# A change to a kernel

A Trainium2 kernel in raw Bass. Each change is traced through the code before it is run; then its result is given, and at the end why.

## The inputs

From the reference program:

~~~python
D_MODEL = 1024
BATCH = 1
SEQ = 256
DEPTH = 1
CHUNK = 64
POOL_GROUPS = 4
POOL_WINDOWS = (2, 4, 8, 16)
POOL_WIDTH = D_MODEL // 2
POOL_GROUP_DIM = POOL_WIDTH // POOL_GROUPS
SB_HEAD_DIM = 64
SB_HEADS = D_MODEL // 128
SB_WIDTH = SB_HEADS * SB_HEAD_DIM
SB_BLOCK = 128
MEM_LEN = 256
X_HEADS = 4
X_HEAD_DIM = D_MODEL // 16
X_WIDTH = X_HEADS * X_HEAD_DIM
N_BRANCHES = 3
D_FF = -(-8 * D_MODEL // (3 * 256)) * 256
RMS_EPS = 1e-6
IN_WIDTH = POOL_WIDTH + 3 * SB_WIDTH + X_WIDTH + N_BRANCHES * D_MODEL
HEAD_DIM = 64
MOBA_HEADS = 8
MOBA_BLOCK = 256
MOBA_TOPK = 3
DSA_HEADS = 8
DSA_MAX_TOPK = 256
IDX_HEADS = 8
IDX_DIM = 64
N_GROUPS = 4
EXPERTS_PER_GROUP = 8
N_EXPERTS = N_GROUPS * EXPERTS_PER_GROUP
EXPERT_TOPK = 2
EXPERT_FF = 512
DISPATCH_BLOCK = 256
Q_CHUNK = 128
ROPE_THETA = 10000.0
NEG = -1e30
MOBA_WIDTH = MOBA_HEADS * HEAD_DIM
DSA_WIDTH = DSA_HEADS * HEAD_DIM
IDX_SCALE = (IDX_HEADS * IDX_DIM) ** -0.5
IN_COLS = sum(IN_SIZES)
def setup_inputs(seed=0):
    out = dict(first_inputs(seed))
    for name, value in second_inputs(seed + 1).items():
        if name != "x":
            out[name + "_2"] = value
    return out
def setup_inputs(seed=0):
    import zlib
    import numpy as np
    out = dict(_drawn_inputs(seed))
    spreads = {}
    factors = {'pool_scale': 2.792,
     'norm_mem': 6.942,
     'norm_ffn_post': 3.063,
     'g_mix_2': 4.26,
     'g_ffn_2': 4.033,
     'b_group_2': 8.0,
     'b_expert_2': 16.01,
     'g_final_2': 8.093}
    for name, (base, spread) in spreads.items():
        noise = np.random.default_rng([zlib.crc32(name.encode()), seed]).standard_normal(out[name].shape)
        drawn = base * np.exp(spread * noise) if base else spread * noise
        out[name] = __import__('jax').numpy.asarray(drawn.astype(out[name].dtype))
    for name, factor in factors.items():
        out[name] = (out[name] * factor).astype(out[name].dtype)
    return out
~~~

## The kernel

This version passes the check below. Parts that the changes do not touch are left out, as marked.

~~~python
import numpy as np
import concourse.bass as bass
from concourse import mybir
F32 = mybir.dt.float32
F32R = mybir.dt.float32r
I32 = mybir.dt.int32
ACT = mybir.ActivationFunctionType
ALU = mybir.AluOpType
AX = mybir.AxisListType
P = 128
T = 256
TB = T // P
D = 1024
KC = D // P
DH = 64
# ... lines 16 to 18 left out
UNIT = 2048
UC = 256
EPS = 1e-6
NEG = -1e30
# ... lines 23 to 25 left out
GROUPS, PER_GROUP = 4, 8
EXPERTS = GROUPS * PER_GROUP
EFF = 512
SLOTS = 32
CHOICE_WARM = 15
QUAD = 4
WINDOWS = (2, 4, 8, 16)
# ... lines 33 to 40 stand in the diff
def make_table():
    t = np.zeros((P, TABLE_W), np.float32)
    def put(name, value):
        a, b = TABLE[name]
        t[:, a:b] = value
# ... lines 46 to 49 left out
    rot = np.zeros((P, P), np.float32)
    for p in range(P):
        if p % DH < DH // 2:
            rot[p + DH // 2, p] = -1.0
# ... lines 54 to 60 stand in the diff
    put("cos", np.tile(np.cos(ang), (1, 2)))
    put("sin", np.tile(np.sin(ang), (1, 2)))
    put("slot", np.arange(SLOTS)[None, :])
    put("rev", EXPERTS - np.arange(EXPERTS)[None, :])
# ... lines 65 to 67 left out
def make_windows():
    b = np.zeros((P, len(WINDOWS), CAUSAL), np.float32)
    for g, w in enumerate(WINDOWS):
        full = np.zeros((T, T), np.float32)
        for t in range(T):
            lo = max(t + 1 - w, 0)
# ... lines 74 to 78 left out
def unit_plan(a):
    units = []
    def add(name, w, c0, kc=KC, cols=UC, k0=0, **more):
        src = w[k0 * P:(k0 + kc) * P, c0:c0 + cols].rearrange("(c p) n -> p c n", p=P)
        units.append(dict(name=name, src=[(0, cols, src)], kc=kc, cols=cols, **more))
# ... lines 84 to 105 left out
    def add_down(i):
        src = down[i * UC:(i + 1) * UC, :].rearrange("(c p) n -> p c n", p=P)
        units.append(dict(name="down", src=[(0, D, src)], kc=2, cols=D, form="F", i=i))
# ... lines 109 to 115 left out
    src = w2.rearrange("(c p) n -> p c n", p=P)
    units.append(dict(name="kiwi", kc=KC, cols=136, form="K",
                      src=[(0, DH, src[:, :, 3584:3584 + DH]), (DH, 136, src[:, :, 3584:3656])]))
# ... lines 119 to 133 left out
ROPED = ("kiwi", "qi", "kb", "qb", "ka", "qa")
EXP_AND_LN = 6
BY_VECTOR = ("merge", "u", "out", "out2", "q", "k", "xq")
BY_HALF = ()
# ... lines 138 to 234 left out
def layers_kernel(nc, a, table, windows, out):
    units = unit_plan(a)
# ... lines 237 to 241 left out
    at = base
    def put(name, shape, dt):
        nonlocal at
        t = nc.alloc_sbuf_tensor_at(name, shape, dt, offset=at)
        at += -(-4 * int(np.prod(shape[1:])) // 32) * 32
        return t
# ... lines 248 to 259 left out
    o_hi = put("o_hi", [P, 10, T], F32R)
    o_lo = put("o_lo", [P, 10, T], F32R)
    o_end = at
    h_at = at
# ... lines 264 to 273 stand in the diff
    w_route = put("w_route", [P, KC, 36], F32)
    b_route = put("b_route", [P, 36], F32)
    softmax = put("softmax", [P, 16], F32)
    index_w = put("index_w", [P, TB, 8], F32)
    best8 = put("best8", [P, TB, 8], F32)
    passes_i = put("passes_i", [P, 1], I32)
# ... lines 280 to 286 stand in the diff
    where = temp_at
    def temp(name, shape, dt=F32, at_=None):
        nonlocal where
        if at_ is None:
            at_ = where
            where += 4 * int(np.prod(shape[1:]))
            assert where <= temp_end, name
# ... lines 294 to 299 stand in the diff
    k1 = temp("k1", [P, 4, T])
    v1 = temp("v1", [P, TB, 512])
# ... lines 302 to 319 left out
    where = heads_end
# ... lines 321 to 333 left out
    even_w3 = nc.alloc_sbuf_tensor_at("even_w3", [P, KC, EFF], F32, offset=x_at)
    sum_hi2 = nc.alloc_sbuf_tensor_at("sum_hi2", [P, KC, T], F32R, offset=arena_at + 6 * SLOT_B)
    sum_lo2 = nc.alloc_sbuf_tensor_at("sum_lo2", [P, KC, T], F32R, offset=arena_at + 7 * SLOT_B)
    extra_w1 = nc.alloc_sbuf_tensor_at("extra_w1", [P, KC, EFF], F32, offset=o_at)
# ... lines 338 to 344 stand in the diff
    def moe(name, shape, dt=F32, where=None):
        nonlocal mo
        size = -(-4 * int(np.prod(shape[1:])) // 32) * 32
        if where is None:
            where = mo
            mo += size
        assert mo <= split_end, name
        return nc.alloc_sbuf_tensor_at(name, shape, dt, offset=where)
# ... lines 353 to 362 left out
    chosen = moe("chosen", [P, TB, EXPERTS])
# ... lines 364 to 374 left out
    ps = nc.alloc_psum_tensor("ps", [P, 8, 512], F32)
    bank_of, banks_of, bank_before = {}, {}, {}
# ... lines 377 to 390 left out
        bank_of[u], banks_of[u], bank_before[u] = banks[0], banks, [last_in.get(bank) for bank in banks]
        for i, bank in enumerate(banks):
# ... lines 393 to 399 left out
    rope_of = {u: r for r, u in enumerate(u for u, x in enumerate(units) if x["name"] in ROPED)}
# ... lines 401 to 407 left out
    def sem(name):
        return nc.alloc_semaphore(name)
# ... lines 410 to 416 left out
    out_act, out_dve = sem("unit_out_act"), sem("unit_out_dve")
    in_mem, in_rows, in_ident, in_table, in_win, in_mix = (
        sem(f"in_{n}") for n in ("mem", "rows", "ident", "table", "windows", "mix"))
# ... lines 420 to 434 left out
    two_sum, pool_sum, dve_sum = sem("two_branch_sum"), sem("pool_merge_sum"), sem("dve_merge_sum")
    hg_ready, route_T, route_out = sem("hg_ready"), sem("route_T"), sem("route_out")
# ... lines 437 to 448 stand in the diff
    in_route, count_done = sem("in_route"), sem("count_done")
    logit_done, route_sel, rank_done, passes_ready = (sem(n) for n in ("logit_done", "route_sel", "rank_done",
# ... lines 451 to 467 left out
    fin_ready = [sem("final_ready0"), sem("final_ready1")]
    def landings(u):
# ... lines 470 to 481 stand in the diff
            eng.wait_ge(out_act, outs(u, False))
    def kind(k):
        return "sb" if k < 8 else "x" if k < 12 else "moba" if k < 20 else "dsa"
# ... lines 485 to 496 left out
    def piece_ended(eng, m):
        u = piece_list[m][0]
        if m + 1 < len(piece_list) and piece_list[m + 1][0] == u:
            eng.wait_ge(piece_done, m + 1 - sum(v < u for v in piece_at))
        else:
            eng.wait_ge(unit_done, u + 1)
# ... lines 503 to 522 left out
    def _(sp):
        def load(u):
# ... lines 525 to 528 left out
            for c0, c1, src in units[u]["src"]:
                sp.dma_start(dst[:, :, c0:c1], src).then_inc(landed[u % 3], 16)
        for tb in range(TB):
            sp.dma_start(h[:, tb, :], a["x"][0, P * tb:P * tb + P, :]).then_inc(in_x[tb], 16)
        for u in range(2):
            dst = ring[:, u, :].rearrange("p (c n) -> p c n", c=KC // 2)
            for half, landing in enumerate((half_in[u], landed[u])):
                part = slice(2 * half, 2 * half + 2)
                sp.dma_start(dst[:, part, :], units[u]["src"][0][2][:, part, :]).then_inc(landing, 16)
# ... lines 538 to 544 left out
        with sp.Fori(2, NF - 1) as i:
            addresses = [sp.snap(i * UC), sp.snap(i * UC + FF), sp.snap(i * 2 - 2)]
            freed = [sp.snap(i * 3 + (S2 - 3 + j - 2)) for j in range(3)]
            for j in range(3):
                s = (S2 + j) % 3
                sp.wait_ge(lo_ready, freed[j])
                if j < 2:
                    dst = ring[:, s, :].rearrange("p (c n) -> p c n", c=KC)
                    src = up_v[:, :, bass.ds(addresses[j], UC)]
                else:
                    dst = ring[:, s, :].rearrange("p (c n) -> p c n", c=2)
                    src = down_v[:, bass.ds(addresses[j], 2), :]
# ... lines 557 to 560 left out
        def expert_load(e, places, which, landing):
            src = sources[which][:, bass.ds(e, 1), :, :].rearrange("p e c n -> p (e c) n")
            sp.dma_start(places[which], src).then_inc(landing, 16)
        def half_load(which, half):
            n = (KC, KC, 4)[which] // 2
            part = slice(n * half, n * half + n)
# ... lines 567 to 609 left out
        for which in range(3):
# ... lines 611 to 616 left out
        for which in (1, 2):
            expert_load(6, third_w, which, in_third3[which])
        for which in range(3):
# ... lines 620 to 641 left out
    def _(pool):
# ... lines 643 to 650 left out
        def inverse_root_by_block(n):
            event = post_event[n]
            for tb in range(TB):
# ... lines 654 to 666 stand in the diff
            pool.wait_ge(piece_out, m + 1)
            nc.gpsimd.tensor_tensor(total, total, part, ALU.add).then_inc(ended, 1)
# ... lines 669 to 695 left out
    def _(pe):
        mm = nc.tensor.matmul
# ... lines 698 to 701 left out
        def unit(u):
            x = units[u]
            kc, cols, s = x["kc"], x["cols"], u % 3
            hi = w_hi[:, s, 0:kc * cols].rearrange("p (c n) -> p c n", c=kc)
            lo = w_lo[:, s, 0:kc * cols].rearrange("p (c n) -> p c n", c=kc)
# ... lines 707 to 713 left out
            for before in bank_before[u]:
                if before is not None:
                    wait_out(pe, *before)
# ... lines 717 to 720 left out
            dense(x, bank_of[u], hi, lo, part_ready).then_inc(unit_done, 1)
# ... lines 722 to 779 left out
        def dense(x, bank, hi, lo, part_ready=None):
# ... lines 781 to 825 left out
        def triple(i):
            for j in range(3):
# ... lines 828 to 830 left out
                hi = w_hi[:, s, :].rearrange("p (c n) -> p c n", **shape)
                lo = w_lo[:, s, :].rearrange("p (c n) -> p c n", **shape)
# ... lines 833 to 836 left out
                dense(x, 2 * j, hi, lo).then_inc(unit_done, 1)
        after_norm = (first["p"], first["mk"], first["g"], first["kiwi"])
        def row(n):
            pe.wait_ge(root_done, mean_turn[norm_event[n]])
            for tb in range(TB):
                scale = stat[:, norm_event[n], 6 + tb:7 + tb].to_broadcast([P, P])
                last = mm(ps[:, (6, 6, 7, 2)[n], P * tb:P * tb + P], scale, ident, start=True, stop=True)
# ... lines 844 to 850 stand in the diff
                                           src[:, tb, P * c:P * c + P], ident)
            return last
        def turn_over(src, g):
            turn_block(src, g, 0)
            turn_block(src, g, 1).then_inc(norm_T, 1)
        def norm(n):
            if n == 0:
                pe.wait_ge(ones_ready, 1)
                keep_warm(8, 0)
                pe.wait_ge(in_ident, 16)
                pe.wait_ge(in_pre, 16)
                nc.tensor.transpose(ps[:, 7, 0:8], rows[0:8, :], ident[0:8, 0:8]).then_inc(vec_T, 1)
# ... lines 863 to 872 left out
            else:
# ... lines 874 to 876 left out
                nc.tensor.transpose(ps[:, 7, 0:44], rows[:, :], ident[0:44, 0:44]).then_inc(vec_T, 1)
                for g in range(4):
                    turn_over(mem_tok, g)
        def scores(k, lo):
            q, kk, v, p0 = head_in(k)
            if k >= lo + 2:
                pe.wait_ge(mid_ready, k - 1)
            bank = 4 + k % 2
# ... lines 885 to 894 left out
            last.then_inc(z_done, 1)
        def middle(k, lo):
            pe.wait_ge(mid_ready, k + 1)
            if k >= lo + 2:
# ... lines 899 to 908 stand in the diff
                        last = nc.tensor.transpose(m[:, T * mb + P * tb:T * mb + P * tb + P],
                                                   src[:, T * tb + P * mb:T * tb + P * mb + P], ident)
# ... lines 911 to 913 left out
            last.then_inc(mid_done, 1)
        def values(pair, lo):
            k = pair[1]
            pe.wait_ge(right_ready, k + 1)
            if k >= lo + 4:
                pe.wait_ge(pair_out, k // 2 - 1)
# ... lines 920 to 923 left out
            for (_, _, v, _), o, r in both:
# ... lines 925 to 928 left out
                last.then_inc(o_done, 1)
# ... lines 930 to 941 left out
        for step, *arg in plan:
# ... lines 943 to 964 left out
            elif step == "unit":
                u = arg[0]
                if units[u]["name"] == "merge":
                    if units[u]["b"] == 0:
                        pe.wait_ge(*((pool_out, 1) if u < G0 else (pair_out, 10)))
                    else:
                        pe.wait_ge(pair_out, 6 if u < G0 else 14)
# ... lines 972 to 974 left out
            elif step == "pool_window":
# ... lines 976 to 978 left out
                for g in range(4):
                    dst = ps[:, 6, T * g:T * g + T] if g < 2 else ps[:, 7, T * (g - 2):T * (g - 2) + T]
                    col = slice(P * g, P * g + P)
                    mm(dst, p_tok[:, 0, col], win[:, g, 0:T], start=True, stop=False)
# ... lines 983 to 989 stand in the diff
                    dst = ps[:, 6, T * g:T * g + T] if g < 2 else ps[:, 7, T * (g - 2):T * (g - 2) + T]
                    last = mm(dst, pool_w_sb[:, g, :], mixed[:, g, :], start=True, stop=True)
                last.then_inc(pool_p, 1)
            elif step == "heads":
                s_, m_, v_ = arg
                lo = 0 if max(s_ + m_ + v_) < 12 else 12
# ... lines 996 to 1000 left out
                if 12 in s_:
                    pe.wait_ge(rope_done, N_ROPE)
# ... lines 1003 to 1016 left out
            elif step == "rope":
                r, u = arg
                wait_out(pe, u)
# ... lines 1020 to 1027 stand in the diff
                    p0 = DH * (i % 2)
                    q, kk, bank = qi[p0:p0 + DH, i // 2, :], ki[p0:p0 + DH, :], 4 + i % 2
# ... lines 1030 to 1032 left out
                    mm(ps[:, bank, P:CAUSAL], q[:, P:T], kk, start=True, stop=True).then_inc(ix_z, 1)
# ... lines 1034 to 1045 left out
        route_logits(3)
        keep_warm(CHOICE_WARM, 5)
# ... lines 1048 to 1056 stand in the diff
            if not looped:
                pe.wait_ge(n3_ready, 2)
            pe.wait_ge(hot_part, q * 2 + 2)
            for c in range(KC):
# ... lines 1061 to 1085 left out
            def add_to_tokens(e):
# ... lines 1087 to 1092 left out
                for tb in range(TB):
                    for g in range(4):
                        part = slice(SLOTS * g, SLOTS * g + SLOTS)
# ... lines 1096 to 1136 left out
    def _(act):
        chain = [0]
        fn = nc.scalar.activation
        def link(ins):
            chain[0] += 1
            ins.then_inc(act_chain, 1)
            act.wait_ge(act_chain, chain[0])
# ... lines 1144 to 1150 stand in the diff
            r += n
        act.dma_start(pool_w_sb[:, :, :], a["w_pool_mix"][0].rearrange("g c d -> c g d")).then_inc(in_mix, 16)
# ... lines 1153 to 1157 left out
        def split_one(u):
# ... lines 1159 to 1163 left out
            fn(w_hi[:, u % 3, 0:n], ring[:, u % 3, 0:n], ACT.Copy).then_inc(hi_ready, 1)
        def split_ffn(i, j):
# ... lines 1166 to 1171 left out
            fn(w_hi[:, s, :], ring[:, s, :], ACT.Copy).then_inc(hi_ready, 1)
        tokens = {"p": p_tok, "v": v1, "vb": vb, "va": va}
        def evacuate(u):
            x = units[u]
            name, j = x["name"], x.get("j", 0)
            full = ps[:, bank_of[u], :]
# ... lines 1178 to 1190 left out
            if name == "mk":
                fn(mk[:, 2 * j:2 * j + 2, :].rearrange("p a b -> p (a b)"), full, ACT.Copy).then_inc(out_act, 1)
            elif name == "mv":
                fn(mv[:, :, UC * j:UC * j + UC], full.rearrange("p (a b) -> p a b", a=2), ACT.Copy)\
                    .then_inc(out_act, 1)
# ... lines 1196 to 1207 stand in the diff
            for tb in range(TB):
                ready(tb)
                ins = fn(junk[:, :], src[:, tb, :], ACT.Square, accum_out=stat[:, event, tb:tb + 1])
# ... lines 1211 to 1216 left out
        def split_half(u, half):
            part = slice(UNIT // 2 * half, UNIT // 2 * half + UNIT // 2)
            act.wait_ge((half_in[u], landed[u])[half], 16)
            fn(w_hi[:, u, part], ring[:, u, part], ACT.Copy).then_inc((hi_half, hi_ready)[half], 1)
        def memory_hi(g):
            act.wait_ge(f_ready, g + 1)
            fn(o_hi[:, 2 * g:2 * g + 2, :].rearrange("p a b -> p (a b)"),
               x_f[:, 2 * g:2 * g + 2, :].rearrange("p a b -> p (a b)"), ACT.Copy).then_inc(xh_ready, 1)
        def squares_of_block(n, tb):
            act.wait_ge(h_tok[tb], 4 * (n - 2) + 4)
            ins = fn(junk[:, :], h[:, tb, :], ACT.Square, accum_out=stat[:, norm_event[n], tb:tb + 1])
            link(ins) if tb == 0 else ins.then_inc(sq_done, 1)
# ... lines 1229 to 1242 stand in the diff
                for tb in range(TB):
                    ins = fn(prob_b[s][:, c[tb]:c[tb + 1]], src[:, c[tb]:c[tb + 1]], ACT.Exp,
                             bias=softmax[:, 8 * s + tb:8 * s + tb + 1], scale=scale,
                             accum_out=softmax[:, 8 * s + 2 + tb:8 * s + 3 + tb])
                    link(ins) if tb == 0 else ins.then_inc(exp_done, 1)
        def middle(k):
            if k >= 12:
                act.wait_ge(mid_done, k + 1)
# ... lines 1251 to 1257 stand in the diff
                act.wait_ge(vec_ready, 1)
                for g in range(2):
# ... lines 1260 to 1296 left out
            elif step == "unit":
# ... lines 1298 to 1309 left out
                elif units[u]["name"] == "out2":
                    half = units[u]["p"]
                    for tb in range(TB if units[u]["j"] else 0):
                        part = h[:, tb, 512 * half:512 * half + 512]
# ... lines 1314 to 1324 left out
            elif step == "sigmoid":
                wait_out(act, (first["merge"], second_merge)[arg[0]] - 1)
                g = (gates, gates2)[arg[0]]
                for b, j in arg[1]:
                    part = g[:, 8 * b + 2 * j:8 * b + 2 * j + 2, :].rearrange("p a b -> p (a b)")
                    fn(part, part, ACT.Sigmoid).then_inc(sig_ready, 1)
            elif step == "finish":
                j = arg[0]
                act.wait_ge(sum_T, (0 if used <= G0 else 4) + j + 1)
                fn(chunks_of(x_hi if used <= G0 else sum_hi2, j), in_chunks(2 + j), ACT.Copy).then_inc(sum_hi, 1)
            elif step == "row":
                pass
            elif step == "pool_window":
                act.wait_ge(pool_w, 1)
                for b in range(2):
                    ins = fn(mixed[:, 2 * b:2 * b + 2, :].rearrange("p a b -> p (a b)"), ps[:, 6 + b, :], ACT.Copy)
                    link(ins) if b == 0 else ins.then_inc(pool_mixed, 1)
            elif step == "heads":
                for k in arg[1]:
# ... lines 1344 to 1349 stand in the diff
                    if i >= 2:
                        act.wait_ge(ix_acc, i - 1)
                    fn(score_b[i % 2][:, 0:CAUSAL], ps[:, 4 + i % 2, 0:CAUSAL], ACT.Relu).then_inc(ix_relu, 1)
            elif step == "ffn":
# ... lines 1354 to 1357 left out
                def gate(i, done):
                    take_low(low_g, 0, done, gate_low)
                    act.wait_ge(gate_out, i + 1)
                    fn(silu_g[:, :], silu_g[:, :], ACT.Silu).then_inc(out_act, 1)
# ... lines 1362 to 1384 left out
        def quad_body(q):
            e0 = act.snap(q * QUAD) if not isinstance(q, int) else 0
            act.wait_ge(xg_half, q + 1)
            fn(xg[:, 0:4, :].rearrange("p a b -> p (a b)"), ps[:, 4, :], ACT.Copy).then_inc(xg_part, 1)
            for e in range(QUAD):
                act.wait_ge(e_up, e0 + (e + 1))
                fn(silu_e[:, :], ps[:, 6, 0:P], ACT.Silu).then_inc(e_silu, 1)
                if e == 0:
                    act.wait_ge(gt_done, q + 1)
                    fn(gate_T[:, 0:2, :].rearrange("p a b -> p (a b)"), ps[:, 4, :], ACT.Copy).then_inc(gt_ready, 1)
                act.wait_ge(e_y, e0 + (e + 1))
                fn(y_part[:, e % 2, :], ps[:, 7, 0:UC], ACT.Copy).then_inc(e_yA, 1)
# ... lines 1397 to 1401 left out
        act.wait_ge(comb_done, n_pass * EXPERTS)
# ... lines 1403 to 1411 left out
        fn(n3[:, 0, :], n3[:, 0, :], ACT.Copy, scale=stat[:, last_event, 6:7]).then_inc(fin_ready[0], 1)
    @block.vector
    def _(dve):
        chain = [0]
        v = nc.vector
        def link(ins):
            chain[0] += 1
            ins.then_inc(dve_chain, 1)
            dve.wait_ge(dve_chain, chain[0])
# ... lines 1421 to 1438 left out
        def flat(x):
            return x.rearrange("p a b -> p (a b)")
# ... lines 1441 to 1464 left out
        def split_half(u, half):
            part = slice(UNIT // 2 * half, UNIT // 2 * half + UNIT // 2)
# ... lines 1467 to 1476 left out
        def memory_lo(g):
            dve.wait_ge(xh_ready, 4 + g + 1)
            part = slice(2 * g, 2 * g + 2)
            v.tensor_tensor(flat(o_lo[:, part, :]), flat(x_f[:, part, :]), flat(o_hi[:, part, :]).bitcast(F32),
                            ALU.subtract).then_inc(x_ready, 1)
# ... lines 1482 to 1489 left out
        def add_block(n, tb, *gs):
            dve.wait_ge(post_root, TB * n + tb + 1)
            for g in gs:
                cols = slice(UC * g, UC * g + UC)
                v.scalar_tensor_tensor(h[:, tb, cols], y_tok[:, tb, cols], stat[:, post_event[n], 6 + tb:7 + tb],
                                       h[:, tb, cols], ALU.mult, ALU.add).then_inc(h_tok[tb], 1)
        def low(n, g):
# ... lines 1497 to 1537 left out
        def maxima(k):
            kd, z, s = kind(k), ps[:, 4 + k % 2, :], k % 2
            dve.wait_ge(z_done, k + 1)
            if kd != "sb":
# ... lines 1542 to 1544 left out
                else:
                    hide = const("hide") if kd == "moba" else score[:, :]
                    for tb, (c0, c1) in enumerate(columns):
                        link(v.tensor_tensor_reduce(out=score_b[s][:, c0:c1], in0=z[:, c0:c1],
                                                    in1=hide[:, c0:c1], scale=1.0, scalar=-3e38, op0=ALU.add,
                                                    op1=ALU.max,
# ... lines 1551 to 1556 stand in the diff
            if kind(k) == "sb":
                v.tensor_tensor(expo_b[k % 2][:, 0:CAUSAL], expo_b[k % 2][:, 0:CAUSAL], m[:, 0:CAUSAL],
                                ALU.subtract).then_inc(expo_ready, 1)
            else:
                n = 2 * T if kind(k) == "x" else CAUSAL
                v.tensor_copy(right_b[k % 2][:, 0:n], m[:, 0:n]).then_inc(right_ready, 1)
        def take_pair(k):
            if k % 2:
                o, c = ps[:, (7, 3)[k // 2 % 2], 0:T], pair_slot(k)
                dve.wait_ge(o_done, k + 1)
                link(v.tensor_copy(o_hi[:, c, :], o))
                v.tensor_tensor(o_lo[:, c, :], o, o_hi[:, c, :].bitcast(F32), ALU.subtract).then_inc(pair_out, 1)
        def weights(k):
# ... lines 1570 to 1579 stand in the diff
                for tb in range(TB):
# ... lines 1581 to 1591 stand in the diff
            dve.wait_ge(sig_ready, (4 * (0, 2, 1)[b] if u < G0 else 12 + 4 * b) + j + 1)
            part, total = (flat(g[:, n + 2 * j:n + 2 * j + 2, :]) for n in (8 * b, 0))
            piece_ended(dve, m)
            v.tensor_tensor(part, part, ps[:, m % 2, :], ALU.mult).then_inc(piece_out, 1)
            if b == 1 and j >= 2:
# ... lines 1597 to 1599 left out
                v.tensor_tensor(total, total, part, ALU.add).then_inc(dve_sum, 1)
        def finish(j, layer):
            count = 4 * layer + j + 1
            dve.wait_ge(sum_hi, count)
            to_hi, to_lo = (sum_hi2, sum_lo2) if layer else (x_hi, x_lo)
# ... lines 1605 to 1616 stand in the diff
        def ffn():
            def gate(i, done):
# ... lines 1619 to 1622 left out
                v.tensor_tensor(halves(silu_g[:, :]), ps[:, 0:2, 0:T], halves(low_g[:, :]), ALU.add).then_inc(gate_read, 1)
                dve.wait_ge(gate_read, i + 1)
                v.tensor_tensor(halves(silu_g[:, :]), halves(silu_g[:, :]), row_twice, ALU.mult).then_inc(gate_out, 1)
            def up(i, done):
                dve.wait_ge(unit_done, done)
                dve.wait_ge(up_low, i + 1)
                v.tensor_tensor(halves(act_f[:, :]), ps[:, 2:4, 0:T], halves(low_u[:, :]), ALU.add).then_inc(up_read, 1)
# ... lines 1630 to 1632 left out
                dve.wait_ge(out_act, i + (outs(G0 - 1, False) + 1))
                v.tensor_tensor(act_f[:, :], act_f[:, :], silu_g[:, :], ALU.mult).then_inc(up_out, 1)
                dve.wait_ge(up_out, i + 1)
            def parts(i):
                o = 2 if isinstance(i, int) and i == NF - 1 else 0
                hi, lo = flat(o_hi[:, o:o + 2, :]), flat(o_lo[:, o:o + 2, :])
                v.tensor_copy(hi, act_f[:, :]).then_inc(act_hi, 1)
                dve.wait_ge(act_hi, i + 1)
                v.tensor_tensor(lo, act_f[:, :], hi.bitcast(F32), ALU.subtract).then_inc(act_ready, 1)
# ... lines 1642 to 1661 left out
        def take_turned(r):
            at_r = route_gain + 4 * (r // 2)
            dve.wait_ge(route_T, r + 1)
            if r >= 2:
# ... lines 1666 to 1672 stand in the diff
            if step == "norm" and arg[0] == 0:
                dve.wait_ge(vec_T, 1)
# ... lines 1675 to 1713 left out
            elif step == "unit":
# ... lines 1715 to 1741 left out
                elif units[u]["name"] == "out2" and units[u]["j"]:
# ... lines 1743 to 1746 left out
                    for tb in range(TB):
                        dve.wait_ge(*((unit_done, u + 1) if tb else (tok_half, wide_pair[u] + 1)))
                        part = h[:, tb, cols]
                        v.tensor_tensor(part, part, ps[:, banks_of[u][tb], :], ALU.add).then_inc(tok_out, 1)
                        wait_out(dve, u, tb)
                        v.tensor_tensor(n3g[:, tb, :, 64 * half:64 * half + 64].rearrange("t c p -> t p c"),
                                        part.rearrange("t (p c) -> t p c", c=KC),
                                        gain_rows[0][:, cols].rearrange("t (p c) -> t p c", c=KC), ALU.mult)\
                            .then_inc(hg_ready, 1)
                        if half:
                            take_turned(2 + tb)
# ... lines 1758 to 1765 stand in the diff
                    gain = vec[:, 16 + g:17 + g]
                    link(v.tensor_scalar(o_hi[:, g, :], src, gain, None, ALU.mult))
                    ins = v.scalar_tensor_tensor(o_lo[:, g, :], src, gain, o_hi[:, g, :].bitcast(F32), ALU.mult,
                                                 ALU.subtract)
                    link(ins) if g < 3 else ins.then_inc(pool_out, 1)
            elif step == "heads":
                if max(sum(arg, [])) < 12:
# ... lines 1773 to 1780 stand in the diff
                    for part, ks in ((take_pair, arg[2]), (maxima, arg[0]), (weights, arg[0])):
                        for k in ks:
                            part(k)
# ... lines 1784 to 1788 left out
            elif step == "index":
                for i in (arg[0], arg[0] + 1):
                    dve.wait_ge(ix_relu, i + 1)
                    for tb, (c0, c1) in enumerate(columns):
                        w, src = index_w[:, tb, i:i + 1], score_b[i % 2][:, c0:c1]
# ... lines 1794 to 1800 left out
                    link(v.tensor_tensor(work[:, :], score[:, :], const("hide"), ALU.add))
# ... lines 1802 to 1807 left out
                link(v.tensor_tensor(score[:, :], score[:, :], const("hide"), ALU.add))
# ... lines 1809 to 1811 left out
        link(v.tensor_scalar(slot_no[:, :], const("slot"), 1.0, None, ALU.add))
# ... lines 1813 to 1846 left out
        dve.wait_ge(rank_done, 1)
# ... lines 1848 to 1864 left out
            link(v.tensor_scalar(exp_in[:, 0, 0:8], const("steps"), r_s[:, 8, 0:1], None, ALU.is_lt))
# ... lines 1866 to 1954 left out
~~~

## The check

Each version is built for the chip and then run in the instruction-level simulator with its race detector on. The run must end, and the outputs must be finite and agree with the reference within bounds. A version can fail by a data race, a semaphore race, a deadlock, NaN or inf, wrong values, a read of memory that it has not written, or a refusal by the build. The simulator fills memory that was never written with NaN and refuses most reads of bytes that still belong to an earlier tile. The race detector takes semaphore waits and drains, with what follows from them, as order. Queue order serves between TensorE's matmuls and transposes, except in the row-tile case below; on another engine it does not order a compute instruction's write after an earlier compute instruction's read, whatever the distance. It also counts as data races, when nothing orders them, two engines on one PSUM bank and 32-partition quadrant, reads included; two matmuls from different row tiles of one tiling mode into one bank and quadrant; and two Pool instructions in which different Q7 cores both read or both write the same 16 partitions, the cores being counted from each operand's start partition. A wait on an engine's compute instruction covers its earlier compute instructions. Most reads of SBUF or PSUM bytes last written under another tensor's name are refused, padding included.

## Change 1, to the kernel above

~~~diff
--- before.py
+++ after.py
@@ -33,8 +33,8 @@
 CAUSAL = P + T
 TABLE = {}
 _at = 0
-for _name, _n in (("ident", P), ("before", P), ("later", P), ("rotate", P), ("keep", CAUSAL), ("hide", CAUSAL),
-                  ("cos", 2 * T), ("sin", 2 * T), ("slot", SLOTS), ("rev", EXPERTS), ("revg", GROUPS), ("steps", 8)):
+for _name, _n in (("later", P), ("rotate", P), ("past", CAUSAL), ("hide", CAUSAL), ("cos", 2 * T), ("sin", 2 * T),
+                  ("before", P), ("slot", SLOTS), ("rev", EXPERTS), ("revg", GROUPS), ("steps", 8), ("ident", P)):
     TABLE[_name] = (_at, _at + _n)
     _at += _n
 TABLE_W = _at
@@ -54,7 +54,7 @@
         else:
             rot[p - DH // 2, p] = 1.0
     put("rotate", rot)
-    put("keep", np.concatenate([i < j, np.ones((P, P)), i < j], 1))
+    put("past", np.where(np.concatenate([i < j, np.ones((P, P), bool), i < j], 1), 0.0, NEG))
     put("hide", np.where(np.concatenate([j <= i, np.ones((P, P), bool), j <= i], 1), 0.0, NEG))
     inv = np.power(np.float32(10000.0), -np.arange(0, DH, 2, dtype=np.float32) / np.float32(DH))
     ang = (np.arange(T, dtype=np.float32)[None, :] * inv[np.arange(P) % (DH // 2)][:, None]).astype(np.float32)
@@ -264,10 +264,13 @@
     h = put("h", [P, TB, D], F32)
     gain_rows = [put(f"gain_row{i}", [P, D], F32) for i in range(2)]
     assert at - h_at == 16384
-    tab_at = at
-    tab = put("tab", [P, TABLE_W], F32)
+    fixed_at = at
+    fixed = put("fixed", [P, 2, P], F32R)
+    later_r, rotate_r = fixed[:, 0, :], fixed[:, 1, :]
+    tab = put("tab", [P, TABLE_W - 2 * P], F32)
     vec = put("vec", [P, 44], F32)
-    ones = put("ones", [P, P], F32)
+    ones_r = put("ones", [P, P], F32R)
+    ones = ones_r[:, :].bitcast(F32)
     stat = put("stat", [P, 8, 8], F32)
     sq_part = put("sq_part", [P, TB, 4], F32)
     minus_half = put("minus_half", [P, TB], F32)
@@ -280,7 +283,7 @@
     assert at <= nc.sbuf_usable_end, (at, nc.sbuf_usable_end)
     def const(name):
         lo, hi = TABLE[name]
-        return tab[:, lo:hi]
+        return tab[:, lo - 2 * P:hi - 2 * P]
     ident = const("ident")
     temp_at = arena_at + 4 * SLOT_B
     temp_end = arena_at + 12 * SLOT_B
@@ -294,6 +297,10 @@
         return nc.alloc_sbuf_tensor_at(name, shape, dt, offset=at_)
     hw = [[temp(f"head_{n}{i}", [P, 2 * T]) for i in range(2)] for n in ("score", "prob", "expo", "right")]
     score_b, prob_b, expo_b, right_b = hw
+    soft_h, soft_l = ([nc.alloc_sbuf_tensor_at(f"soft_{n}{i}", [P, CAUSAL], F32R, offset=temp_at + 2048 * (at0 + i))
+                       for i in range(2)] for n, at0 in (("high", 2), ("low", 0)))
+    rope_h, rope_l = ([nc.alloc_sbuf_tensor_at(f"rope_{n}{i}", [P, 2 * T], F32R, offset=temp_at + 2048 * (at0 + i))
+                       for i in range(2)] for n, at0 in (("high", 2), ("low", 6)))
     heads_end = where
     p_tok = temp("p_tok", [P, TB, 512])
     q1 = temp("q1", [P, 4, T])
@@ -338,7 +345,7 @@
     extra_w3 = nc.alloc_sbuf_tensor_at("extra_w3", [P, KC, EFF], F32, offset=h_at)
     n3 = nc.alloc_sbuf_tensor_at("n3", [P, TB, D], F32, offset=o_at)
     assert TABLE["sin"][1] - TABLE["later"][0] == TB * D
-    n3g = nc.alloc_sbuf_tensor_at("n3g", [P, TB, KC, P], F32, offset=tab_at + 4 * TABLE["later"][0])
+    n3g = nc.alloc_sbuf_tensor_at("n3g", [P, TB, KC, P], F32, offset=fixed_at)
     n3T = nc.alloc_sbuf_tensor_at("n3T", [P, 2, 4, P], F32, offset=o_at + 16384)
     assert U % 3 == 0
     mo = split_place(U - 1)
@@ -437,12 +444,14 @@
     vec_T = sem("vec_T")
     sq_done, mean_done, root_done, norm_T = (sem(n) for n in ("sq_done", "mean_done", "rstd_done", "norm_T"))
     pool_w, pool_mixed, pool_p, pool_out = (sem(n) for n in ("pool_w", "pool_mixed", "pool_p", "pool_out"))
-    z_done, prep_done, exp_done, mid_ready, mid_done, expo_ready, a_done, right_ready, o_done, pair_out = (
-        sem(n) for n in ("z_done", "prep_done", "exp_done", "mid_ready", "mid_done", "expo_ready", "a_done",
+    z_done, prep_done, exp_done, mid_ready, mid_done, expo_ready, soft_full, soft_high, right_ready, o_done, pair_out = (
+        sem(n) for n in ("z_done", "prep_done", "exp_done", "mid_ready", "mid_done", "expo_ready", "soft_full", "soft_high",
                          "right_ready", "o_done", "pair_out"))
     merged_ready = sem("merged_ready")
     act_hi, act_ready = sem("ffn_act_hi"), sem("ffn_act_ready")
     rot_done, rope_done, wi_T = sem("rot_done"), sem("rope_done"), sem("wi_out")
+    fixed_ready = sem("fixed_ready")
+    rope_hi, rope_full, rope_cos, rope_lo = (sem(n) for n in ("rope_hi", "rope_full", "rope_cos", "rope_lo"))
     ix_z, ix_relu, ix_acc = sem("index_z"), sem("index_relu"), sem("index_acc")
     act_chain, dve_chain = sem("act_chain"), sem("dve_chain")
     ones_ready = sem("ones_ready")
@@ -470,12 +479,14 @@
         return 16 * sum(len(units[v]["src"]) for v in range(u % 3, u + 1, 3))
     def outs(u, vector):
         return sum((x["name"] in BY_VECTOR) == vector for x in units[:u + 1]
-                   if x["form"] not in ("F", "W") and x["name"] not in BY_HALF + ("merge",))
+                   if x["form"] not in ("F", "W") and x["name"] not in BY_HALF + ("merge",) + ROPED)
     def wait_out(eng, u, half=1):
         if units[u]["name"] == "merge":
             eng.wait_ge(piece_out, piece_at[u] + len(units[u]["js"]) - 1 + half)
         elif units[u]["form"] == "W":
             eng.wait_ge(tok_out, 2 * wide_pair[u] + half + 1)
+        elif units[u]["name"] in ROPED:
+            eng.wait_ge(*((rope_lo, rope_of[u] + 1) if rope_of[u] < 2 else (rope_cos, rope_of[u] - 1)))
         elif units[u]["name"] in BY_VECTOR:
             eng.wait_ge(out_dve, outs(u, True))
         else:
@@ -654,13 +665,14 @@
                 pool.wait_ge(post_mean, TB * n + tb + 1)
                 nc.gpsimd.tensor_tensor(stat[:, event, 6 + tb:7 + tb], stat[:, event, 2 + tb:3 + tb],
                                         minus_half[:, tb:tb + 1], ALU.pow).then_inc(post_root, 1)
-        rest = TABLE["ident"][1]
+        rest = TABLE["ident"][0]
         inverse_root(0)
         pool.wait_ge(landed[4 % 3], landings(4))
         pool.dma_start(win[:, :, :], windows).then_inc(in_win, 16)
         inverse_root(1)
         pool.wait_ge(landed[6 % 3], landings(6))
-        pool.dma_start(tab[:, rest:], table[:, rest:]).then_inc(in_table, 16)
+        pool.dma_start(prob_b[0][:, 0:2 * P], table[:, 0:2 * P]).then_inc(in_table, 16)
+        pool.dma_start(tab[:, 0:rest - 2 * P], table[:, 2 * P:rest]).then_inc(in_table, 16)
         def add_branch(g, b, j, ended, m):
             total = g[:, 2 * j:2 * j + 2, :].rearrange("p a b -> p (a b)")
             part = g[:, 8 * b + 2 * j:8 * b + 2 * j + 2, :].rearrange("p a b -> p (a b)")
@@ -844,7 +856,7 @@
             last.then_inc(row_done, 1)
         def keep_warm(n, bank):
             for _ in range(n):
-                mm(ps[:, bank, 0:P], ones[:, :], ones[:, :], start=True, stop=True)
+                mm(ps[:, bank, 0:P], ones, ones, start=True, stop=True)
         def turn_block(src, g, tb):
             for c in (2 * g, 2 * g + 1):
                 last = nc.tensor.transpose(ps[:, 2 + g, T * (c % 2) + P * tb:T * (c % 2) + P * tb + P],
@@ -899,10 +911,15 @@
                 pe.wait_ge(right_ready, k - 1)
             m, src = ps[:, (6, 2)[k % 2], :], prob_b[k % 2]
             if kind(k) == "sb":
-                later = const("later")
-                mm(m[:, 0:T], later, src[:, 0:T], start=True, stop=False)
-                mm(m[:, P:T], ones[:, :], src[:, T:CAUSAL], start=False, stop=True)
-                last = mm(m[:, T:CAUSAL], later, src[:, T:CAUSAL], start=True, stop=True)
+                high, low = soft_h[k % 2], soft_l[k % 2]
+                if k == 0:
+                    pe.wait_ge(fixed_ready, 1)
+                mm(m[:, 0:T], later_r, high[:, 0:T], start=True, stop=False)
+                mm(m[:, 0:T], later_r, low[:, 0:T], start=False, stop=False)
+                mm(m[:, P:T], ones_r[:, :], high[:, T:CAUSAL], start=False, stop=False)
+                mm(m[:, P:T], ones_r[:, :], low[:, T:CAUSAL], start=False, stop=True)
+                mm(m[:, T:CAUSAL], later_r, high[:, T:CAUSAL], start=True, stop=False)
+                last = mm(m[:, T:CAUSAL], later_r, low[:, T:CAUSAL], start=False, stop=True)
             elif kind(k) == "x":
                 for tb in range(TB):
                     for mb in range(TB):
@@ -983,7 +1000,7 @@
                     last = mm(dst[:, P:T], p_tok[:, 1, col], win[:, g, T:CAUSAL], start=False, stop=True)
                 last.then_inc(pool_w, 1)
             elif step == "pool_mix":
-                pe.wait_ge(in_table, 16)
+                pe.wait_ge(in_table, 32)
                 pe.wait_ge(pool_mixed, 1)
                 pe.wait_ge(in_mix, 16)
                 for g in range(4):
@@ -1020,8 +1037,8 @@
                 if r >= 1:
                     pe.wait_ge(rope_done, r)
                 n = T if r == 0 else 2 * T
-                mm(ps[:, 7, 0:n], const("rotate"), prob_b[r % 2][:, 0:n], start=True, stop=True)\
-                    .then_inc(rot_done, 1)
+                mm(ps[:, 7, 0:n], rotate_r, rope_h[r % 2][:, 0:n], start=True, stop=False)
+                mm(ps[:, 7, 0:n], rotate_r, rope_l[r % 2][:, 0:n], start=False, stop=True).then_inc(rot_done, 1)
             elif step == "index":
                 pe.wait_ge(rope_done, 3)
                 for i in (arg[0], arg[0] + 1):
@@ -1048,9 +1065,9 @@
         pe.wait_ge(route_sel, 1)
         mm(ps[:, 4, 0:2 * EXPERTS], const("before"), chosen[:, :, :].rearrange("p b e -> p (b e)"), start=True,
            stop=False)
-        mm(ps[:, 4, EXPERTS:2 * EXPERTS], ones[:, :], chosen[:, 0, :], start=False, stop=True).then_inc(rank_done, 1)
-        mm(ps[:, 7, 0:EXPERTS], ones[:, :], chosen[:, 0, :], start=True, stop=False)
-        mm(ps[:, 7, 0:EXPERTS], ones[:, :], chosen[:, 1, :], start=False, stop=True).then_inc(count_done, 1)
+        mm(ps[:, 4, EXPERTS:2 * EXPERTS], ones, chosen[:, 0, :], start=False, stop=True).then_inc(rank_done, 1)
+        mm(ps[:, 7, 0:EXPERTS], ones, chosen[:, 0, :], start=True, stop=False)
+        mm(ps[:, 7, 0:EXPERTS], ones, chosen[:, 1, :], start=False, stop=True).then_inc(count_done, 1)
         def quad_body(q):
             looped = not isinstance(q, int)
             e0 = pe.snap(q * QUAD) if looped else q * QUAD
@@ -1144,7 +1161,7 @@
         nc.scalar.add_instruction(mybir.InstLoadActFuncSet(act_func_set_id=EXP_AND_LN, ins=[], outs=[],
                                                            name=nc.get_next_instruction_name()))
         act.dma_start(rows[0:8, :], a["norm_mix_pre"][0].rearrange("(r n) -> r n", n=P)).then_inc(in_pre, 16)
-        act.dma_start(ident, table[:, 0:P]).then_inc(in_ident, 16)
+        act.dma_start(ident, table[:, TABLE["ident"][0]:TABLE_W]).then_inc(in_ident, 16)
         r = 8
         for name, n in (("norm_mem", 8), ("pool_scale", 4), ("norm_ffn_pre", 8), ("g_mix_2", 8), ("g_ffn_2", 8)):
             act.dma_start(rows[r:r + n, :], a[name][0].rearrange("(r n) -> r n", n=P)).then_inc(in_rows, 16)
@@ -1196,12 +1213,13 @@
             elif name == "kiwi":
                 act.wait_ge(sq_done, 4)
                 link(fn(score_b[0][0:8, 0:T], full[0:8, T:2 * T], ACT.Copy, scale=512.0 ** -0.5))
-                fn(prob_b[0][:, 0:T], full[:, 0:T], ACT.Copy).then_inc(out_act, 1)
+                fn(rope_h[0][:, 0:T], full[:, 0:T], ACT.Copy).then_inc(rope_hi, 1)
             elif name in ROPED:
                 r = rope_of[u]
                 if r >= 2:
-                    act.wait_ge(rope_done, r - 1)
-                fn(prob_b[r % 2][:, :], full, ACT.Copy).then_inc(out_act, 1)
+                    act.wait_ge(rot_done, r - 1)
+                    act.wait_ge(rope_full, min(r - 1, 2))
+                fn(rope_h[r % 2][:, :], full, ACT.Copy).then_inc(rope_hi, 1)
             else:
                 raise ValueError(name)
         def squares(event, src, ready, junk=junk):
@@ -1229,14 +1247,14 @@
         def scores(k):
             s = k % 2
             if kind(k) == "sb":
-                act.wait_ge(z_done, k + 1)
+                act.wait_ge(prep_done, k + 1)
                 if k >= 2:
-                    act.wait_ge(mid_ready, k - 1)
-                link(fn(score_b[s][:, 0:CAUSAL], ps[:, 4 + s, 0:CAUSAL], ACT.Abs))
+                    act.wait_ge(mid_done, k - 1)
+                link(fn(score_b[s][:, 0:CAUSAL], expo_b[s][:, 0:CAUSAL], ACT.Abs))
                 link(fn(score_b[s][:, 0:CAUSAL], score_b[s][:, 0:CAUSAL], ACT.Exp, scale=-1.0))
                 fn(score_b[s][:, 0:CAUSAL], score_b[s][:, 0:CAUSAL], ACT.Ln, bias=1.0).then_inc(exp_done, 1)
             else:
-                act.wait_ge(prep_done, k - 7)
+                act.wait_ge(prep_done, k + 1)
                 scale = 1.0 if kind(k) == "x" else 0.125
                 c = (0, T, 2 * T) if kind(k) == "x" else (0, P, CAUSAL)
                 src = ps[:, 4 + s, :] if kind(k) == "x" else score_b[s]
@@ -1251,7 +1269,11 @@
                 fn(right_b[k % 2][:, 0:CAUSAL], ps[:, (6, 2)[k % 2], 0:CAUSAL], ACT.Copy).then_inc(right_ready, 1)
             if kind(k) == "sb":
                 act.wait_ge(expo_ready, k + 1)
-                fn(right_b[k % 2][:, 0:CAUSAL], expo_b[k % 2][:, 0:CAUSAL], ACT.Exp).then_inc(a_done, 1)
+                fn(right_b[k % 2][:, 0:CAUSAL], expo_b[k % 2][:, 0:CAUSAL], ACT.Exp).then_inc(right_ready, 1)
+        def soft_high_part(k):
+            if kind(k) == "sb":
+                act.wait_ge(soft_full, k + 1)
+                fn(soft_h[k % 2][:, :], score_b[k % 2][:, 0:CAUSAL], ACT.Copy).then_inc(soft_high, 1)
         used = 0
         for step, *arg in plan:
             if step == "norm" and arg[0] == 0:
@@ -1344,6 +1366,8 @@
                     middle(k)
                 for k in arg[0]:
                     scores(k)
+                for k in arg[0]:
+                    soft_high_part(k)
             elif step == "index":
                 for i in (arg[0], arg[0] + 1):
                     act.wait_ge(ix_z, i + 1)
@@ -1551,6 +1575,13 @@
                                                     accum_out=softmax[:, 8 * s + 4 + tb:8 * s + 5 + tb]))
                 v.tensor_scalar(softmax[:, 8 * s:8 * s + 2], softmax[:, 8 * s + 4:8 * s + 6],
                                 -1.0 if kd == "x" else -0.125, None, ALU.mult).then_inc(prep_done, 1)
+        def hide_later(k):
+            if kind(k) == "sb":
+                dve.wait_ge(z_done, k + 1)
+                if k >= 2:
+                    dve.wait_ge(right_ready, k - 1)
+                v.tensor_tensor(expo_b[k % 2][:, 0:CAUSAL], ps[:, 4 + k % 2, 0:CAUSAL], const("past"), ALU.add)\
+                    .then_inc(prep_done, 1)
         def take_middle(k):
             m = ps[:, (6, 2)[k % 2], :]
             dve.wait_ge(mid_done, k + 1)
@@ -1570,10 +1601,10 @@
             kd, z, s = kind(k), ps[:, 4 + k % 2, :], k % 2
             dve.wait_ge(exp_done, k + 1)
             if kd == "sb":
-                soft = prob_b[s][:, 0:CAUSAL]
-                link(v.scalar_tensor_tensor(soft, z[:, 0:CAUSAL], 0.0, score_b[s][:, 0:CAUSAL], ALU.max, ALU.add))
-                link(v.tensor_tensor(expo_b[s][:, 0:CAUSAL], z[:, 0:CAUSAL], soft, ALU.subtract))
-                v.tensor_tensor(soft, soft, const("keep"), ALU.mult).then_inc(mid_ready, 1)
+                soft, seen = score_b[s][:, 0:CAUSAL], expo_b[s][:, 0:CAUSAL]
+                v.scalar_tensor_tensor(soft, seen, 0.0, soft, ALU.max, ALU.add).then_inc(soft_full, 1)
+                dve.wait_ge(soft_full, k + 1)
+                link(v.tensor_tensor(seen, seen, soft, ALU.subtract))
             else:
                 cut = (0, T, 2 * T) if kd == "x" else (0, P, CAUSAL)
                 link(v.reciprocal(softmax[:, 8 * s + 6:8 * s + 8], softmax[:, 8 * s + 2:8 * s + 4]))
@@ -1581,11 +1612,12 @@
                     part = prob_b[s][:, cut[tb]:cut[tb + 1]]
                     ins = v.tensor_scalar(part, part, softmax[:, 8 * s + 6 + tb:8 * s + 7 + tb], None, ALU.mult)
                     link(ins) if tb == 0 else ins.then_inc(mid_ready, 1)
-        def keep_past(k):
+        def soft_low_part(k):
             if kind(k) == "sb":
-                dve.wait_ge(a_done, k + 1)
-                right = right_b[k % 2][:, 0:CAUSAL]
-                v.tensor_tensor(right, right, const("keep"), ALU.mult).then_inc(right_ready, 1)
+                s = k % 2
+                dve.wait_ge(soft_high, k + 1)
+                v.tensor_tensor(soft_l[s][:, :], score_b[s][:, 0:CAUSAL], soft_h[s][:, :].bitcast(F32), ALU.subtract)\
+                    .then_inc(mid_ready, 1)
         def piece(m):
             u, b, j = piece_list[m]
             g = gates if u < G0 else gates2
@@ -1605,12 +1637,29 @@
             v.tensor_tensor(chunks_of(to_lo, j), in_chunks(2 + j), chunks_of(to_hi, j).bitcast(F32), ALU.subtract)\
                 .then_inc(merged_ready, 1)
         roped = {"qi": qi, "kb": kb, "qb": qb, "ka": ka, "qa": qa}
+        def take_roped(u):
+            r, src = rope_of[u], ps[:, bank_of[u], :]
+            s, n = r % 2, T if r == 0 else 2 * T
+            dve.wait_ge(rope_hi, r + 1)
+            if r >= 2:
+                dve.wait_ge(rope_done, r - 1)
+            v.tensor_tensor(rope_l[s][:, 0:n], src[:, 0:n], rope_h[s][:, 0:n].bitcast(F32), ALU.subtract)\
+                .then_inc(rope_lo, 1)
+            if r < 2:
+                dve.wait_ge(rope_lo, r + 1)
+                v.tensor_tensor(expo_b[s][:, 0:n], rope_h[s][:, 0:n].bitcast(F32), rope_l[s][:, 0:n].bitcast(F32),
+                                ALU.add).then_inc(rope_full, 1)
+            else:
+                v.tensor_tensor(expo_b[s][:, 0:n], src[:, 0:n], const("cos")[:, 0:n], ALU.mult).then_inc(rope_cos, 1)
         def rope(r, u):
-            wait_out(dve, u)
             s, n = r % 2, T if r == 0 else 2 * T
             name = units[u]["name"]
             dst = ki[:, :] if r == 0 else flat(roped[name][:, 2 * units[u]["j"]:2 * units[u]["j"] + 2, :])
-            link(v.tensor_tensor(expo_b[s][:, 0:n], prob_b[s][:, 0:n], const("cos")[:, 0:n], ALU.mult))
+            if r < 2:
+                dve.wait_ge(rope_full, r + 1)
+                link(v.tensor_tensor(expo_b[s][:, 0:n], expo_b[s][:, 0:n], const("cos")[:, 0:n], ALU.mult))
+            else:
+                dve.wait_ge(rope_cos, r - 1)
             dve.wait_ge(rot_done, r + 1)
             link(v.tensor_tensor(right_b[s][:, 0:n], ps[:, 7, 0:n], const("sin")[:, 0:n], ALU.mult))
             v.tensor_tensor(dst, expo_b[s][:, 0:n], right_b[s][:, 0:n], ALU.add).then_inc(rope_done, 1)
@@ -1666,7 +1715,7 @@
                 dve.wait_ge(logit_part, r - 1)
             v.tensor_tensor(n3T[:, r % 2, :, :], in_chunks(4 + r % 2),
                             vec[:, at_r:at_r + 4].unsqueeze(2).to_broadcast([P, 4, P]), ALU.mult).then_inc(route_out, 1)
-        v.memset(ones[:, :], 1.0).then_inc(ones_ready, 1)
+        v.memset(ones, 1.0).then_inc(ones_ready, 1)
         dve.wait_ge(ones_ready, 1)
         used = 0
         for step, *arg in plan:
@@ -1758,8 +1807,12 @@
                 elif u == out20 + 2:
                     take_turned(0)
                     take_turned(1)
+                elif u in rope_of:
+                    take_roped(u)
             elif step == "pool_mix":
-                dve.wait_ge(in_table, 16)
+                dve.wait_ge(in_table, 32)
+                v.tensor_copy(flat(fixed[:, :, :]), prob_b[0][:, 0:2 * P]).then_inc(fixed_ready, 1)
+                dve.wait_ge(fixed_ready, 1)
                 dve.wait_ge(pool_p, 1)
                 for g in range(4):
                     src = ps[:, 6 + g // 2, T * (g % 2):T * (g % 2) + T]
@@ -1773,8 +1826,8 @@
                     for k in arg[0]:
                         if kind(k) != "sb":
                             maxima(k)
-                    for part, ks in ((take_middle, arg[1]), (take_pair, arg[2]), (keep_past, arg[1]),
-                                     (weights, arg[0])):
+                    for part, ks in ((take_middle, arg[1]), (take_pair, arg[2]), (hide_later, arg[0]),
+                                     (weights, arg[0]), (soft_low_part, arg[0])):
                         for k in ks:
                             part(k)
                 else:
~~~

### Trace

1. Hunks in order.
- Table: order becomes later, rotate, past, hide, cos, sin, before, slot, rev, revg, steps, ident. `keep` becomes additive `past`.
- SBUF: `fixed` (F32R, 2 x 128) precedes a `tab` shorter by 256 columns; `ones_r` is F32R and `ones` its F32 view. `const` subtracts 256.
- Aliases: soft_h on prob_b, soft_l on score_b; rope_h on prob_b, rope_l on right_b. `n3g` moves to `fixed_at`.
- Semaphores: a_done goes; soft_full, soft_high, fixed_ready, rope_hi, rope_full, rope_cos, rope_lo arrive. `outs` and `wait_out` treat ROPED apart.
- Pool: two table DMAs, the first into prob_b[0]; in_table reaches 32.
- PE: F32R matmuls in middle and rope, fixed_ready wait at k=0, `ones` spelling.
- ACT: ident source columns, rope evacuation, sb scores, right_ready from Exp, soft_high_part.
- DVE: hide_later, weights, soft_low_part, take_roped, rope, the memset, the copy into `fixed`.

2. Table layout. later 0:128, rotate 128:256, past 256:640, hide 640:1024, cos 1024:1536, sin 1536:2048, before 2048:2176, slot to 2208, rev to 2240, revg to 2244, steps to 2252, ident 2252:2380. `sin` end minus `later` start is 2048 = TB*D, so the assertion holds. Old tab: 9520 bytes padded to 9536. New: 1024 + 8496 padded to 8512, again 9536; no growth. Pool writes tab[0:1996] from table[256:2252], equal widths. ACT writes ident, tab[1996:2124], from 128 columns. Every column is written once. `n3g` covers fixed plus tab[0:1792], ending at `sin`; `before`, needed afterwards, stays outside.

3. Who writes `fixed` before PE reads it? DVE at pool_mix waits `in_table, 32`, copies prob_b[0][:, 0:256] and increments fixed_ready; PE waits it at k == 0. Only both DMAs give 32, so no partial count serves. Could soft_h[0] overwrite the staged table first? soft_high_part(0) waits soft_full, which DVE raises only after its copy. The old `later` and `keep` uses relied on pool_mix preceding the first sb step, so fixed_ready comes from the earlier plan step. Whether other early tensors share prob_b[0]'s bytes when the DMA lands lies in left-out lines.

4. F32R operands. `later_r` and `rotate_r` are written by a tensor_copy with F32R output; values 0, 1, -1 are exact. soft_h and rope_h are ACT outputs in F32R, the lows DVE outputs in F32R, as with w_hi and o_lo. `ones_r` is the odd one: `v.memset(ones, 1.0)` writes through the F32 view and PE reads it as F32R. The value 1.0 needs no rounding and the tensor name is the same. Whether the builder demands a rounding producer the Trainium skill does not say; this stays a modest risk. PE's `ones` uses pass an AP, which matmul takes.

5. Do the masked values behave? seen = z - 1e30 gives -1e30; Abs 1e30, Exp(-1e30) 0, Ln(0+1) 0; soft = max(-1e30,0)+0 = 0. seen - soft = -1e30, minus m stays there, Exp gives 0. That equals the old product with keep at both places. For visible entries the formula is unchanged. No inf appears.

6. Middle's PSUM groups: m[0:T] starts with high, adds low; m[P:T] adds ones times high and low; then m[T:CAUSAL] starts. Its start clears the bank's bits, but nothing accumulates into 0:T afterwards. The sums are sound.

7. Run the sb pipeline, heads 0 and 1. DVE hide_later(0), (1): z_done 1, 2; prep_done 1, 2. ACT scores wait prep_done 1, 2; exp_done 1, 2. DVE weights(0): soft in place, soft_full 1, then seen - soft; weights(1) likewise. ACT soft_high_part(0) after soft_full 1. DVE soft_low_part(0) after soft_high 1, mid_ready 1. PE middle(0) waits mid_ready 1. ACT issues scores for both before the highs; DVE issues weights for both before the lows. No cycle. soft_l written over score_b elementwise: the DVE subtract that read score_b is linked, and ACT's Copy is covered by soft_high.

8. Heads 2, 3, with middles 0, 1 in that step. DVE take_middle(0) increments expo_ready; ACT Exp(0) makes right_ready 1; hide_later(2) waits `right_ready, k - 1` = 1. That covers the ACT read of expo_b[0] before its overwrite. ACT scores(2) waits mid_done 1, so PE's reads of soft_l[0] and soft_h[0] are over before score_b[0] and later soft_h[0] are rewritten. PE scores(2) waits mid_ready 1, after every DVE read of bank 4; ACT no longer reads that bank for sb. DVE take_middle precedes hide_later, so the wait can be met.

9. right_ready changes owner: ACT for 0..7, DVE for 8..11, ACT from 12. Can DVE's increment for 8 stand in for ACT's for 7? ACT runs middle(7) before scores(8) under the staged plan; exp_done 9 covers it, then weights(8), mid_ready 9, PE middle(8), mid_done 9, take_middle(8). The eighth increment thus precedes the ninth. The 11 to 12 transfer was already there.

10. prep_done: sb adds eight, so x head 8 waits 9, and its maxima is the ninth increment. Head 12 waits 13. The old k-7 plus 8 agrees. Head 8's Exp into prob_b[0] follows ACT middle(6), which waited expo_ready 7, behind mid_done 7; soft_h[0] is no longer read.

11. Rope r = 0. ACT copies score_b, then rope_h[0][0:T], rope_hi 1. DVE waits it, writes rope_l[0], rope_lo 1, then expo_b as high + low, rope_full 1. wait_out gives rope_lo 1 for PE, covering both bank readers and, through rope_hi, the ACT link for the index weights. rope(0) waits rope_full 1 for its cosine product and rot_done 1 before right_b overwrites rope_l. PE values reading right_b earlier precede the unit's matmuls; the evacuate wait itself is left out.

12. Rope r = 2. ACT waits rot_done 1 and rope_full 1: PE and DVE readers of rope_h[0] are done. DVE waits rope_hi 3 and rope_done 1, rewriting rope_l[0] and expo_b[0]; rope_cos 1. wait_out uses rope_cos r-1 = 1, which covers rope_lo. r = 4: rot_done 3, rope_full 2; PE's rope(2) waited rope_cos 1, after DVE's subtract read rope_h. Last r the same. The `rope_done` wait on DVE now needs rope(r-2) to precede unit r in the plan; that plan is left out, so a cycle is neither shown nor excluded.

13. Counts: ROPED evacuations lose their out_act increment, and `outs` drops the same names, kiwi included. a_done's only printed waiter goes with its increment. `const("keep")` has no remaining printed user.

14. Weighing. No certain fault appears on the printed lines. Residual risks are the memset view of `ones_r`, the unseen plan behind take_roped, and early sharing of prob_b[0]. The riskiest new access is soft_l over score_b, read by PE, closed by `act.wait_ge(mid_done, k - 1)`. The forecast is a pass.

Verdict before the run: it passes the check (chance of passing: 75 in 100).

### Result

The version passed the check. It also gave the right result on a Trainium2 chip.

## Why change 1 passed

A near version failed with a data race:

~~~text
RaceCondition: Single-core race (core 0)
WRITE(rope_high0_82) without proper synchronization with prior op READ(rope_high0_82) which is DVE instruction #335, but this WRITE is only synchronized with DVE instructions through #334.
Prior Instruction I-6469 : DVE TensorTensor wait:S[rope_lo]>=1 out=[dt.float32@head_expo0_74_set:[[512, 128], [1, 256]]] in=[dt.float32@rope_high0_82_set:[[512, 128], [1, 256]], dt.float32@rope_low0_84_set:[[512, 128], [1, 256]]] op=AluOpType.add  update:S[rope_full]++1
[cut]
~~~

From that version to this one:

~~~diff
--- before.py
+++ after.py
@@ -1219,4 +1219,5 @@
                 if r >= 2:
                     act.wait_ge(rot_done, r - 1)
+                    act.wait_ge(rope_full, min(r - 1, 2))
                 fn(rope_h[r % 2][:, :], full, ACT.Copy).then_inc(rope_hi, 1)
             else:
~~~

The fragile place is the reuse of `rope_h[0]` by ACT at r = 2. It has two kinds of reader: PE's rotate matmul, and DVE, which subtracts it to form `rope_l` and, for r < 2, adds high and low into `expo_b`. In `take_roped` the subtract raises `rope_lo` and the add comes after it, raising `rope_full`. At r = 0 PE's rope step waits only `rope_lo` (at r = 1 it also waits `rope_done`), so `rot_done` at 1, which is what ACT waits at r = 2, proves the subtract finished and says nothing of the add.

`act.wait_ge(rope_full, min(r - 1, 2))` supplies the rest: 1 at r = 2, and 2 from r = 3 on, since the add runs only twice. From r = 4 DVE's last read for the previous user is the subtract, and `rope_cos`, raised after it, is what PE waited for.

The near version lacks that line. Its message has a WRITE of `rope_high0` ordered through DVE #334 while the read by #335, the `ALU.add` that updates `rope_full`, is open. #334 is likely the subtract raising `rope_lo`; the message does not name it. The deciding rule comes from the check: off TensorE, only waits and drains, with what follows from them, order engine accesses, and `rot_done` at 1 reaches no further than `rope_lo`. The passing run and the chip run agree with this; no chip run of the near version is shown.

The trace in hindsight. The forecast was right. Step 12 decided it: "ACT waits rot_done 1 and rope_full 1: PE and DVE readers of rope_h[0] are done", which names both waits though not why the first alone falls short. Step 14 names another access, `soft_l` over `score_b`, as the riskiest; its closing wait does hold. Step 3's plan order and early sharing of `prob_b[0]`, and step 12's unit order, rested on left-out lines. The run settles those doubts for the simulator, and shows that the build accepts the memset through the F32 view of `ones_r`, left open in step 4.

To carry over. When an operand buffer gains a second reader on another engine, list every read of it before the next write and check that the writer's wait reaches the last read, not only the one whose semaphore the consumer engine waited on.
